# A change to a kernel

A Trainium2 kernel in Tile. Each change is traced through the code before it is run; then its result is given, and at the end why.

## The inputs

From the reference program:

~~~python
D_MODEL = 1024
BATCH = 1
SEQ = 256
DEPTH = 4
GRID_W = 64
CTX_LEN = 256
N_MIXERS = 3
N_ATTN_LAYERS = (DEPTH + 2) // N_MIXERS
N_RWKV_LAYERS = (DEPTH + 1) // N_MIXERS
N_POOL_LAYERS = DEPTH // N_MIXERS
N_MOD = 6
EPS = 1e-6
N_HEADS = 16
N_KV_HEADS = 4
HEAD_DIM = D_MODEL // N_HEADS
GQA_REP = N_HEADS // N_KV_HEADS
Q_WIDTH = N_HEADS * HEAD_DIM
KV_WIDTH = N_KV_HEADS * HEAD_DIM
QKV_WIDTH = Q_WIDTH + 2 * KV_WIDTH
ROPE_THETA = 10000.0
Q_BLOCK = 128
RWKV_HEAD = 64
RWKV_HEADS = D_MODEL // RWKV_HEAD
DECAY_LORA = 64
ICLR_LORA = 64
GATE_LORA = 160
GN_EPS = RWKV_HEAD * 1e-5
N_DIRS = 2
POOL_WINDOWS = (2, 4, 8, 16)
POOL_GROUP = D_MODEL // len(POOL_WINDOWS)
D_FF = 4 * D_MODEL
kernel_name = "hybrid_attn_rwkv7_pool_dit"
~~~

The reference program's inputs, by name, type and shape:

~~~text
x: float32 [1, 256, 1024]
c: float32 [1, 1024]
ctx: float32 [1, 256, 1024]
c_ctx: float32 [1024]
w_mod: float32 [4, 1024, 6144]
b_mod: float32 [4, 6144]
norm1_g: float32 [4, 1024]
norm2_g: float32 [4, 1024]
mlp_w_in: float32 [4, 1024, 4096]
mlp_w_out: float32 [4, 4096, 1024]
attn_w_qkv: float32 [2, 1024, 1536]
attn_q_gain: float32 [2, 64]
attn_k_gain: float32 [2, 64]
attn_w_o: float32 [2, 1024, 1024]
rwkv_mu: float32 [1, 6, 1024]
rwkv_w_rkv: float32 [1, 3, 1024, 1024]
rwkv_w0: float32 [1, 2, 1024]
rwkv_w1: float32 [1, 2, 1024, 64]
rwkv_w2: float32 [1, 2, 64, 1024]
rwkv_a0: float32 [1, 2, 1024]
rwkv_a1: float32 [1, 2, 1024, 64]
rwkv_a2: float32 [1, 2, 64, 1024]
rwkv_g1: float32 [1, 1024, 160]
rwkv_g2: float32 [1, 160, 1024]
rwkv_k_k: float32 [1, 1024]
rwkv_k_a: float32 [1, 1024]
rwkv_r_k: float32 [1, 1024]
rwkv_ln_g: float32 [1, 1024]
rwkv_ln_b: float32 [1, 1024]
rwkv_w_o: float32 [1, 1024, 1024]
pool_w: float32 [1, 4, 256, 256]
pool_scale: float32 [1, 1024]
~~~

## The kernel

This version passes the check below. Parts that the changes do not touch are left out, as marked.

~~~python
import numpy as np
import concourse.bass as bass
import concourse.tile as tile
from concourse import mybir
from contextlib import ExitStack, contextmanager
F32 = mybir.dt.float32
F32R = mybir.dt.float32r
AF = mybir.ActivationFunctionType
ALU = mybir.AluOpType
PSUM = bass.MemoryType.PSUM
D = 1024
T = 256
# ... lines 13 to 16 left out
class Kern:
    def __init__(self, ctx, tc, d):
        self.ctx, self.tc, self.nc, self.d = ctx, tc, tc.nc, d
        nc = tc.nc
        P = lambda n, b, **k: ctx.enter_context(tc.tile_pool(name=n, bufs=b, **k))
# ... lines 22 to 44 left out
        cc = self.v["c"]
        e = self.const.tile([128, 8, 2], F32, name="sil")
        nc.scalar.activation(e, cc, AF.Exp, scale=-1.0)
# ... lines 48 to 51 left out
        nc.vector.tensor_mul(self.sc[:, :, 0:2], cc, e)
# ... lines 53 to 66 left out
    def ordered(self, on, steps):
        traced = self.nc.cur_bb.bb.instructions
        n = len(traced)
        steps()
        for i in list(traced[n:]) if on else ():
            if i.engine == mybir.EngineType.PE:
                if self.pe:
                    self.tc.add_manual_dep(i, self.pe.name, mybir.DependencyInfo(mybir.DependencyClass.NoSync,
                                           mybir.DependencyReason.DATA), reason="ordered")
                self.pe = i
    def pool(self, name, bufs=1, **k):
# ... lines 78 to 86 left out
    def tables_after(self, inst):
        with self.tc.issue_after(inst.ins):
            load = self.nc.scalar.preload_act_table_set(TABLES)
        with self.tc.issue_after(load.ins):
            yield
    @contextmanager
    def weights(self, name, nraw):
        with ExitStack() as st:
            P = lambda n, b, **k: st.enter_context(self.pool(name + n, b, **k))
            self.wraw, self.tmp = P("_raw", nraw), P("_tmp", 2)
            self.psa, self.psq = P("_psa", 2, space=PSUM), P("_psq", 1, space=PSUM)
            yield
    @contextmanager
    def products(self, name, n, split, pieces=1):
        self.split, self.pieces, self.ring = split, pieces, []
        with self.pool(name, n, space=PSUM) as self.psm, self.pool(name + "_sp", split) as self.wsp:
            yield
# ... lines 104 to 107 left out
    def fill(self, n):
        for _ in range(min(n, len(self.todo))):
            self.mods_step(*self.todo.pop(0))
    def sums(self, n):
        for _ in range(min(n, len(self.coming))):
# ... lines 113 to 125 left out
    def opening(self, c, A, p, out, rows):
# ... lines 127 to 129 left out
        yield
        p, t, out = p[:, c % 2], rows[:, c % 2], out[:, c]
# ... lines 132 to 141 left out
        yield
    def mods_step(self, i, g, k):
        nc = self.nc
        if (g, k) == (0, 0):
            m = self.modp.tile([128, 48, 2], F32, name="mod", tag="mod")
            self.mods[i] = dict(mod=m, B0=m[:, 0:8], G0=m[:, 16:24], B1=m[:, 24:32], G1=m[:, 40:48])
# ... lines 148 to 218 left out
    def mm3s(self, ws, xs, parts, nk=8):
        out = [self.psm.tile([128, NT], F32, name="mm", tag="mm")[:, :parts[-1][1]] for _ in ws]
# ... lines 221 to 264 left out
    def norm_tiles(self, pool, bufs=8):
        return [[pool.tile([128, NT], F32R, name="h" + z, tag="h" + z, bufs=bufs) for z in "HL"] for k in range(8)]
    def norm_split(self, A, B, lo, hi, pool, bufs=8):
# ... lines 268 to 272 left out
    def resid(self, ps, G, o, s, final=True):
        a, b = STREAMS[s]
        self.nc.vector.scalar_tensor_tensor(self.x[o][:, a:b], ps, G[:, o, s:s + 1], self.x[o][:, a:b],
# ... lines 276 to 278 left out
    def project(self, src, xs, G, lo, hi, final=True, nk=8, then=None):
        for o2 in range(4):
            raws = self.load(src(o2))
            tiles = [None, None]
            for parts in ([[p] for p in self.parts(lo, hi)] if final and o2 == 3 else [self.parts(lo, hi)]):
                p, q = parts[0][0], parts[-1][1]
                for j, raw in enumerate(raws):
                    if tiles[j] is None:
# ... lines 287 to 289 left out
                    for a, b in parts:
                        self.resid(ps[:, a:b], G, 2 * o2 + j, (a + lo) // T, final)
# ... lines 292 to 295 left out
    def mlp(self, i, lo, hi):
        nc, d = self.nc, self.d
        n = hi - lo
        with self.products(f"pm{i}", 4, 3), self.pool(f"mlp{i}") as pool:
# ... lines 300 to 331 left out
            assert not self.coming or self.coming[0][1:] == (0, 0)
    def pool_layer(self, i, j):
        nc, d = self.nc, self.d
        with self.products(f"pp{i}", 2, 2), self.pool(f"pool{i}") as pool, self.pool(f"pz{i}", 2, space=PSUM) as psz:
# ... lines 336 to 345 left out
            for g in range(4):
                if g % 2 == 0:
                    w = [z.rearrange("p (g k a) c -> p g k (a c)", g=2, k=2) for z in self.split_w(raw[:, g // 2])]
                outs = [self.psm.tile([128, NT], F32, name="mm", tag="mm") for _ in range(2)]
                for s, (a, b) in enumerate(STREAMS):
                    ps = psz.tile([128, 2, 256], F32, name="z", tag="z")
                    for tb in range(2):
                        n = 0
                        for kk in range(2):
                            hh, hl = [z[:, a + tb * 128:a + tb * 128 + 128] for z in h[2 * g + kk]]
                            wh, wl = [z[:, g % 2, kk] for z in w]
                            for x, y in ((hh, wh), (hl, wh), (hh, wl)):
# ... lines 358 to 368 left out
    def first_products(self, j, h):
# ... lines 370 to 372 left out
        self.mods[0] = dict(mod=m, B0=m[:, 0:8], G0=m[:, 16:24], B1=m[:, 24:32], G1=m[:, 40:48], A0=A)
# ... lines 374 to 377 left out
        parts = [self.split_tiles() for _ in range(4)]
        pv = [self.psm.tile([128, 2, 256], F32, name="mm", tag="mm") for _ in range(2)]
        pk = [self.psm.tile([128, NT], F32, name="mm", tag="mm") for _ in range(2)]
        def op_d(k):
            next(steps[k])
# ... lines 383 to 393 left out
        def op_k(k):
            hh, hl = h[k]
            for p, (wh, wl) in zip(pk, w[0]):
                for z, (x, y) in enumerate(((wh, hh), (wl, hh), (wh, hl))):
                    nc.tensor.matmul(p, lhsT=x[:, k], rhs=y, start=(k == z == 0), stop=(k == 7 and z == 2))
        def op_v(k):
            wh, wl = [x(k) for x in w[1]]
            for t in range(4):
                xh, xl = [x[:, t * 128:(t + 1) * 128] for x in h[k]]
                for z, (x, y) in enumerate(((xh, wh), (xl, wh), (xh, wl))):
                    nc.tensor.matmul(pv[t // 2][:, t % 2], lhsT=x, rhs=y, start=(k == z == t % 2 == 0), stop=(k == 7 and z == 2),
                                     skip_group_check=True)
        ops = dict(d=op_d, m=op_d, w=op_w, s=op_s, n=op_n, k=op_k, v=op_v)
# ... lines 407 to 412 left out
    def attn_layer(self, i, j, last):
        nc, d = self.nc, self.d
        nq = T if last else NT
        with ExitStack() as st:
# ... lines 417 to 486 left out
            if i:
# ... lines 488 to 495 left out
                for t in range(4):
                    ps = self.psm.tile([128, NT], F32, name="mm", tag="mm")
                    n = 0
                    for k in range(8):
                        hh, hl = [z[:, t * 128:(t + 1) * 128] for z in h[k]]
                        wh, wl = [w(k) for w in vw]
                        for a, b in ((hh, wh), (hl, wh), (hh, wl)):
# ... lines 503 to 549 left out
    def rwkv_layer(self, i):
        nc, d, v = self.nc, self.d, self.v
        with self.pool("rwR", side="right") as R:
# ... lines 553 to 555 left out
            G = self.need(i, 1)["G0"]
            with self.pool("rwW", side="right") as W, self.pool("ps_w", 1, space=PSUM, side="right") as psw:
                with self.pool("rwU") as U, self.pool("ps_u", 1, space=PSUM) as psu:
                    y = self.rwkv_scan(R, W, U, psw, psu, k, vv, r, hid, xr)
                self.scope.enter_context(self.weights("wb", 3))
                self.rwkv_output(R, W, psw, y, G)
    def rwkv_output(self, R, W, ps, y, G):
# ... lines 563 to 565 left out
        for o in range(8):
# ... lines 567 to 574 left out
            if o == 0:
                end = []
                for z, tag in enumerate(("key", "ta")):
                    t = W.tile([128, NT], F32, name=tag, tag=tag)
                    nc.sync.dma_start(t, d["w_ro_end"][:, z * NT:z * NT + NT])
                    H, L = [R.tile([128, NT], F32R, name="kvr", tag="kvr", bufs=24) for _ in range(2)]
# ... lines 581 to 585 left out
            for st, (a, b) in enumerate(STREAMS):
                self.resid(p[:, a:b], G, o, st, False)
        for st, (a, b) in enumerate(STREAMS):
            for o in range(8):
                p = bank()[:, a:b]
                self.mm3(p, end[o], lambda kk: [x[:, a:b] for x in y[7]], 1)
                self.resid(p, G, o, st)
            self.rstd(st)
    def rwkv_project(self, R, M, i):
# ... lines 595 to 604 left out
        hs = [M.tile([128, NT], F32, name="h", tag="h", bufs=8) for _ in range(8)]
# ... lines 606 to 624 left out
        def mix(mi, spare=False, dst=None):
            out = []
            first = not xx
            for k in range(8):
# ... lines 629 to 636 left out
                elif spare:
                    H, L = [R.tile([128, NT], F32R, name="kvr", tag="kvr", bufs=24) for _ in range(2)]
# ... lines 639 to 708 left out
        rest = [R.tile([128, NT], F32R, name="kvr", tag="kvr", bufs=24) for _ in range(6)]
# ... lines 710 to 712 left out
    def rwkv_scan(self, R, W, U, ps, psu, K, V, Rr, hid, xr):
# ... lines 714 to 730 left out
        rows = lambda g: slice(64 * g, 64 * g + 64)
        q4 = lambda ap: ap.rearrange("p (q t) -> p q t", q=4)
        g = lambda dd: 1 - dd
        units = [(dd, hh, q) for hh in range(2) for q in range(4) for dd in range(2)]
# ... lines 735 to 740 left out
        for z, (t, (_, l)) in enumerate(zip(shared, xr)):
            (nc.vector.tensor_copy, nc.scalar.copy)[z % 2](t, l)
        xr = [(h, t) for (h, _), t in zip(xr, shared + [l for _, l in xr[6:]])]
        queue = [(o, kk) for o in range(2, 8) for kk in range(8)]
        blocks = {}
        def block(o):
            raw = [W.tile([128, 4, 128], F32, name=n, tag=n, bufs=2) for n in ("yc", "yvar")]
            w = [U.tile([128, 8, 128], F32R, name=n, tag=n, bufs=2) for n in ("XR", "VU")]
# ... lines 749 to 754 left out
            blocks[o] = w, psu.tile([128, NT], F32, name="rps", tag=("chain", "yps")[o % 2], bufs=1)
        def later(n):
            for _ in range(min(n, len(queue))):
# ... lines 758 to 768 left out
        def warm(z):
            at = lambda plan: plan[min(self.it + 4, len(plan) - 1)].get(z, 0)
            for _ in range(at(WARM)):
                self.tc.keep_in_program_order(nc.tensor.matmul(wb[:, 0:T], lhsT=busy[:, 0:128], rhs=busy, start=True, stop=True))
            later(at(LATER))
        with self.pool("rwDram", 1, space=bass.MemoryType.DRAM) as dr:
# ... lines 775 to 791 left out
            def front_a(cc, s, w2, st):
                kc = K[cc]
                sl = slice(s * T, s * T + T)
                pk = pt(0)
                nc.tensor.matmul(pk[:, :T], lhsT=w2[32:64, 2], rhs=hid["kinv"][:, sl], start=True, stop=True)
                kkn = W.tile([128, T], F32, name="kkn")
                nc.vector.scalar_tensor_tensor(kkn, kc[:, sl], v["k_k"][:, cc:cc + 1], pk[:, :T], op0=ALU.mult, op1=ALU.mult)
                yield
# ... lines 800 to 802 left out
                self.in_turn([nc.tensor.matmul(pz[dd][:, z * T:z * T + T], lhsT=w2[rows(dd), z], rhs=hid[n][rows(dd), sl],
                                               start=True, stop=True) for z, n in enumerate("wa") for dd in range(2)])
                warm("a")
                for dd in range(2):
                    nc.scalar.activation(tw[:, dd], pz[dd][:, :T], AF.Tanh, bias=hb[:, dd, cc:cc + 1], scale=0.5)
                for dd in range(2):
                    nc.scalar.activation(ta[:, dd], pz[dd][:, T:], AF.Tanh, bias=hb[:, 2 + dd, cc:cc + 1], scale=0.5)
# ... lines 810 to 823 left out
                nc.scalar.activation(key, ta, AF.Identity, scale=ka[:, 0, cc:cc + 1], bias=ka[:, 1, cc:cc + 1])
# ... lines 825 to 829 left out
            def front_b(cc, s, st, it):
                E, iL = st["E"], st["iL"]
                AR = W.tile([128, 4, 2, 2, 64], F32, name="AR", tag="AR", bufs=3)
                KB = W.tile([128, 2, 4, 2, 64], F32, name="KB", tag="KB", bufs=2)
                for dd in range(2):
# ... lines 835 to 838 left out
                    nc.gpsimd.tensor_mul(AR[:, :, 1, g(dd)], tv(Rr[cc][:, s * T:s * T + T]), E[:, dd, :, 1:65])
                yield
                NG = U.tile([128, 2, 2, 4, 3, 64], F32, name="NG", tag="NG", bufs=2)
                for dd in range(2):
                    pg = [pt().rearrange("p (q z x) -> p q z x", q=4, z=2) for _ in range(2)]
                    self.in_turn([nc.tensor.matmul(flat(pg[hh][:, q]), lhsT=flat(KB[rows(hh), dd, q]),
                                                   rhs=AR[rows(hh), q, :, g(dd)], start=True, stop=True)
                                  for q in range(4) for hh in range(2)])
                    warm("b")
                    for hh in range(2):
                        nc.vector.tensor_mul(NG[:, dd, hh, :, 0:2], pg[hh], c["gmask"].rearrange("p (z x) -> p z x", z=2)
                                             .unsqueeze(1).broadcast_to([128, 4, 2, 64]))
                    nc.sync.dma_start(full(Ls[it % NB], g(dd)), NG[rows(g(dd)), dd, :, :, 0].rearrange("p h q x -> p (h q) x"))
                    yield
                st.update(AR=AR, KB=KB, NG=NG)
                base(st, it)
            def front_c(cc, s, st):
                vc, rc = V[cc], Rr[cc]
                lo = s * T
                sl = slice(lo, lo + T)
                AR, KB, NG, key = [st[n] for n in ("AR", "KB", "NG", "key")]
                XR = U.tile([128, 2, 4, 2, 64], F32, name="XR", tag="XR", bufs=2)
                VU = U.tile([128, 2, 4, 2, 64], F32, name="VU", tag="VU", bufs=2)
                for dd in range(2):
# ... lines 863 to 866 left out
                    nc.scalar.copy(NG[:, dd, :, :, 2], pn.rearrange("p q (h x) -> p h q x", h=2))
                    yield
# ... lines 869 to 873 left out
                yield
# ... lines 875 to 881 left out
                for dd in range(2):
                    for par in range(2):
                        nc.scalar.copy(VU[rows(dd), dd, par::2].rearrange("p q h x -> p q (h x)"), pv[rows(par), dd])
                st.update(XR=XR, VU=VU)
                yield
                ks = W.tile([128, T], F32, name="ks")
                nc.gpsimd.tensor_add(ks, key[:, 0], key[:, 1])
                nc.vector.scalar_tensor_tensor(ks, rc[:, sl], v["r_k"][:, cc:cc + 1], ks, op0=ALU.mult, op1=ALU.mult)
# ... lines 890 to 892 left out
            def base(st, it):
                L, X = Ls[it % NB], Xs[it % NB]
# ... lines 895 to 911 left out
                by_row = lambda ap: ap.unsqueeze(2).broadcast_to([64, 8, 8, 8])
                by_col = lambda ap: ap.rearrange("p a b -> p b a").unsqueeze(1).broadcast_to([64, 8, 8, 8])
                nc.vector.tensor_mul(tm, by_row(N16[:, 0:8, 8:16]), by_col(Z[:, 8:16, 8:16]))
                nc.vector.tensor_reduce(wt, tm, axis=mybir.AxisListType.X, op=ALU.add)
                nc.vector.tensor_mul(tm, by_row(Z[:, 0:8, 0:8]), by_col(wt))
                nc.vector.tensor_reduce(Z[:, 0:8, 8:16], tm, axis=mybir.AxisListType.X, op=ALU.add, negate=True)
                nc.vector.tensor_copy(Zt, Z.rearrange("p a b -> p b a"))
                XX = [U.tile([128, 2, 4, 64], F32, name="XT", tag="XT", bufs=2),
                      U.tile([128, 2, 4, 64], F32, name="X", tag="X", bufs=2)]
                for y in range(2):
                    nc.sync.dma_start(diag(X[y]), (Z, Zt)[y])
                for y in range(2):
                    for gg in range(2):
                        nc.sync.dma_start(XX[y][rows(gg)].rearrange("p h q t -> p (h q) t"), full(X[y], gg))
                st["XT"], st["X"] = XX
            def bank():
                return psu.tile([128, 2, 4, 64], F32, name="inv", tag="inv", bufs=2)
            def mv(st):
                NG, VU, XR = [st[n] for n in ("NG", "VU", "XR")]
                p = bank()
                for dd, hh, q in units:
                    nc.tensor.matmul(p[rows(g(dd)), hh, q], lhsT=NG[rows(dd), dd, hh, q, 0], rhs=VU[rows(dd), dd, q, hh],
                                     start=True, stop=True)
                warm("k")
                nc.scalar.copy(XR[:, :, :, 1], p)
                yield
            def levels(st):
                NG, XT, X = [st[n] for n in ("NG", "XT", "X")]
                L = lambda rw, dd, hh, q: NG[rw, dd, hh, q, 0]
                of = lambda t: (lambda rw, dd, hh, q: t[rw, hh, q])
                def prod(lhs, rhs):
                    p = bank()
                    for dd, hh, q in units:
                        u = (rows(g(dd)), dd, hh, q)
                        nc.tensor.matmul(p[u[0], hh, q], lhsT=lhs(*u), rhs=rhs(*u), start=True, stop=True)
                    return p
                for lv, m in enumerate((16, 32)):
                    def cols(t, z):
                        if m == 16:
                            return t.rearrange("p h q (k z m) -> p (h q) k z m", z=2, m=m)[:, :, :, z]
                        return t.rearrange("p h q (z m) -> p (h q) z m", z=2)[:, :, z]
                    Tz = Tm[lv]
                    p = prod(L, of(X))
                    warm("l")
                    if lv == 0:
                        nc.vector.tensor_mul(cols(Tz, 0), cols(p, 0), lmask.unsqueeze(1).broadcast_to([128, 8, 2, 16]))
                    else:
                        nc.scalar.mul(cols(Tz, 0), cols(p, 0), odd[:, 0:1])
                    yield
                    p = prod(of(Tz), of(XT))
                    if lv == 0:
                        p2 = prod(of(XT), of(Tz))
                    warm("m")
                    nc.vector.tensor_sub(cols(XT, 1), cols(XT, 1), cols(p, 1))
                    if lv == 0:
                        nc.vector.tensor_sub(cols(X, 0), cols(X, 0), cols(p2, 0))
                        yield
            def chunks(st):
                AR, NG, XR, VU, XT = [st[n] for n in ("AR", "NG", "XR", "VU", "XT")]
                G1 = U.tile([128, 2, 4, 64], F32, name="G1")
                for hh in range(2):
                    p = psu.tile([128, 4, 2, 64], F32, name="inv", tag="inv", bufs=2)
                    for q in range(4):
                        for dd in range(2):
                            nc.tensor.matmul(flat(p[rows(g(dd)), q]), lhsT=XT[rows(g(dd)), hh, q],
                                             rhs=flat(XR[rows(g(dd)), hh, q]), start=True, stop=True)
                    warm("h")
                    nc.scalar.copy(G1[:, hh], p[:, :, 0])
                    for dd in range(2):
                        nc.scalar.mul(VU[rows(g(dd)), dd, :, hh], p[rows(g(dd)), :, 1], -1.0)
                    yield
                P = U.tile([128, 2, 4, 64], F32, name="P", tag="P", bufs=2)
                Rp = U.tile([128, 2, 4, 64], F32, name="Rp", tag="Rp", bufs=2)
                pd = [psu.tile([128, 4, 2, 64], F32, name="inv", tag="inv", bufs=2) for _ in range(2)]
                self.in_turn([nc.tensor.matmul(flat(pd[dd][rows(hh), q]), lhsT=G1[rows(g(dd)), hh, q],
                                               rhs=flat(NG[rows(g(dd)), dd, hh, q, 1:3]), start=True, stop=True)
                              for hh in range(2) for q in range(4) for dd in range(2)])
                warm("i")
                for dd in range(2):
                    p = pd[dd]
# ... lines 992 to 997 stand in the diff
                    for q in range(4):
                        for hh in range(2):
# ... lines 1000 to 1014 stand in the diff
                P, Rp, Q, yp, lam = [st[n] for n in ("P", "Rp", "Q", "yp", "lam")]
                for q in range(4):
                    if s == 1 and q == 0:
                        S = U.tile([128, 2, 64], F32, name="S", tag="S", bufs=3)
                        nc.gpsimd.tensor_copy(S, Q[:, :, 0])
                        yield
                        yield
                        continue
                    So = S
                    if not (s == 0 and q == 3):
                        bank = psu.tile([128, NT], F32, name="chain", tag="chain", bufs=1)
                        p = bank[:, 0:128].rearrange("p (d t) -> p d t", d=2)
                        for dd in range(2):
                            for hh in range(2):
                                nc.tensor.matmul(p[rows(hh), dd], lhsT=P[rows(hh), dd, q], rhs=So[rows(hh), dd],
                                                 start=True, stop=True)
                        warm("x")
                        S = U.tile([128, 2, 64], F32, name="S", tag="S", bufs=3)
                        for dd in range(2):
                            nc.vector.scalar_tensor_tensor(S[:, dd], p[:, dd], lam[:, dd, q:q + 1], Q[:, dd, q],
                                                           op0=ALU.mult, op1=ALU.add)
                    yield
                    for dd in range(2):
                        for hh in range(2):
                            nc.tensor.matmul(yp[rows(hh), dd, q * 64:q * 64 + 64], lhsT=So[rows(hh), dd],
                                             rhs=Rp[rows(hh), dd, q], start=False, stop=True, skip_group_check=True)
                    if q < 3:
                        yield
            def finish_a(cc, s, yp, y2):
                sl = slice(s * T, s * T + T)
                y = self.sqr[:, 0:T]
                nc.scalar.copy(y, yp[:, 0])
                nc.vector.tensor_add(y, y, yp[:, 1, ::-1])
                yield
                yp = pt(0).rearrange("p (a t) -> p a t", a=2)
                nc.tensor.matmul(yp[:, 0], lhsT=c["center"], rhs=y, start=True, stop=True)
                nc.scalar.square(y, yp[:, 0])
                nc.scalar.copy(y2[0][:, sl], yp[:, 0])
                yield
                nc.tensor.matmul(yp[:, 1], lhsT=c["meanH"], rhs=y, start=True, stop=True)
                last[0] = nc.scalar.copy(y2[1][:, sl], yp[:, 1])
# ... lines 1056 to 1062 stand in the diff
                nc.vector.scalar_tensor_tensor(r, var, 1.5, r, op0=ALU.add, op1=ALU.mult)
# ... lines 1064 to 1069 stand in the diff
                nc.vector.tensor_mul(y, y, pf)
                H, L = [R.tile([128, NT], F32R, name="kvr", tag="kvr", bufs=24) for _ in range(2)]
                nc.scalar.copy(H, y)
                nc.vector.tensor_sub(L, y, H.bitcast(F32))
                out.append((H, L))
            out, ycs, last = [], [], [None]
            order = [(cc, s) for cc in range(8) for s in (1, 0)]
            S = None
            w2s = {}
            fl = lambda t: t.rearrange("p d q z t -> p (d q z t)")
            sts = {}
            def stage(op, n):
                cc, s = order[n]
                st = sts[n] = sts.get(n, {})
                if op == "a":
                    if s == 1:
                        w2s[cc] = [W.tile([128, 3, 128], F32, name="wl", tag="wl", bufs=2)]
                        nc.sync.dma_start(w2s[cc][0], d["w_l2"][cc][:, 0:3])
                    return front_a(cc, s, w2s[cc][0], st)
                if op == "b":
                    if n == 0:
                        clear()
                    return front_b(cc, s, st, n)
                if op == "c":
                    return front_c(cc, s, st)
                if op == "k":
                    return mv(st)
                if op == "l":
                    return levels(st)
                if op == "h":
                    if s == 1:
                        w2s[cc].append(W.tile([128, 2, 128], F32, name="wg", tag="wg", bufs=3))
                        nc.sync.dma_start(w2s[cc][1], d["w_l2"][cc][:, 3:5])
                    return chunks(st)
                if op == "x":
                    return chain(st, s)
                if op == "f":
                    if s == 1:
                        ycs.append([W.tile([128, NT], F32, name=n, tag=n, bufs=2) for n in ("yc", "yvar")])
# ... lines 1109 to 1139 stand in the diff
    "attn": [("rot", 128), ("cos", 256), ("sin", 256)],
    "pool": [("window", 2048)],
    "rwkvA": [("sel", 256)],
    "rwkvB": [("center", 128), ("gmask", 128), ("lmask", 32), ("odd32", 1), ("eye64", 64),
              ("scanm", 256)],
}
# ... lines 1146 to 1155 stand in the diff
LATER_SPLIT = 3
LEND = -2
EARLY, SINGLE = 7, 6
VECS = [("c", (8, 2)), ("b_mod", (4, 48)), ("norm_g", (4, 16)), ("pool_scale", (8,)), ("qk_gain", (2, 2)),
        ("mu", (6, 8)), ("w0", (2, 8)), ("a0", (2, 8)), ("k_k", (8,)), ("k_a", (8,)), ("r_k", (8,)), ("ln_g", (8,)),
        ("ln_b", (8,))]
HEADS = [4 * (2 * P + hf) + r for P in range(2) for r in range(4) for hf in range(2)]
def consts():
    f = np.float32
    c = {}
    eye = np.eye(128, dtype=f)
    c["ident"] = eye
    c["meanD"] = np.full((128, 128), 1.0 / D, f)
    t = np.arange(T)
    win = np.zeros((T, 4, T), f)
    for g, w in enumerate((2, 4, 8, 16)):
        lo, hi = np.clip(t - w // 2, 0, T), np.clip(t + w // 2, 0, T)
        inside = (t[:, None] >= lo) & (t[:, None] < hi)
        win[:, g] = inside * (f(1) / (hi - lo).astype(f)) - np.eye(T, dtype=f)
    c["window"] = win.reshape(2, 128, 4 * T).transpose(1, 0, 2).reshape(128, 8 * T)
    c["meanH"] = np.kron(np.eye(2, dtype=f), np.ones((64, 64), f)) / 64
    c["center"] = eye - c["meanH"]
    rot = np.zeros((128, 128), f)
    for p in range(128):
        if p % 64 < 32:
            rot[p + 32, p] = -1.0
        else:
            rot[p - 32, p] = 1.0
    c["rot"] = rot
    nf = 16
    inv = (f(10000.0) ** (-np.arange(nf, dtype=f) / f(nf))).astype(f)
    ar = (t // 64).astype(f)[:, None] * inv
    ac = (t % 64).astype(f)[:, None] * inv
    ang = np.concatenate([ar, ac], 1).astype(f).T
    ang = np.tile(ang, (4, 1)).astype(np.float64)
    c["cos"] = np.cos(ang).astype(f)
    c["sin"] = np.sin(ang).astype(f)
    sel = np.zeros((128, 8, 32), f)
    for o in range(8):
        for hf in range(2):
            sel[hf * 64:hf * 64 + 64, o, 2 * o + hf] = 1
    c["sel"] = sel.reshape(128, 256)
    a, b = np.meshgrid(np.arange(64), np.arange(64), indexing="ij")
    c["gmask"] = np.tile(np.concatenate([a < b, a <= b], 1).astype(f), (2, 1))
    k, z = a // 16, b[:, :32] // 16
    c["lmask"] = np.tile(k[:, :32] == 2 * z + 1, (2, 1)).astype(f)
    c["odd32"] = np.tile(a[:, :1] // 32, (2, 1)).astype(f)
    c["eye64"] = np.tile(np.eye(64, dtype=f), (2, 1))
    sm = np.ones((128, 4, 64), f)
    sm[:, :, 0] = 0
    c["scanm"] = sm.reshape(128, 256)
    return {"c_" + g: np.ascontiguousarray(np.concatenate([c[n] for n, _ in L], 1)) for g, L in CONSTS.items()}
def chan(a):
    a = np.asarray(a)
    a = a.reshape(a.shape[:-1] + (a.shape[-1] // 128, 128))
    return np.moveaxis(a, -1, 0)
def pieces(w):
    K, N = w.shape
    return np.ascontiguousarray(w.reshape(K // 128, 128, N // 256, 2, 128).transpose(2, 1, 3, 0, 4))
def layout(inp):
    inp = {k: np.asarray(v) for k, v in inp.items()}
    d = {}
    xx = np.concatenate([inp["x"][0], inp["ctx"][0]], 0)
    d["xT"] = np.ascontiguousarray(xx.T.reshape(8, 128, NT).transpose(1, 0, 2))
    d["w_mod"] = inp["w_mod"]
    wm = inp["w_mod"][0, :, :2048].reshape(8, 128, 2, 8, 128)
    d["w_mod0"] = np.ascontiguousarray(wm.transpose(3, 1, 0, 2, 4)).reshape(8, 128, 8, 256)
    d["w_in"] = np.stack([pieces(inp["mlp_w_in"][i]) for i in range(4)])
    wo = inp["mlp_w_out"]
    d["w_out"] = np.stack([np.concatenate([pieces(wo[i, f * 1024:(f + 1) * 1024]) for f in range(4)]) for i in range(4)])
    d["pool_w"] = np.ascontiguousarray(inp["pool_w"][0].reshape(2, 4, 128, 2, 128).transpose(2, 0, 1, 3, 4)).reshape(128, 2, 8, 128)
    hp = np.concatenate([np.arange(h * 64, h * 64 + 64) for h in HEADS])
    wq = inp["attn_w_qkv"]
    d["w_qk"] = np.stack([pieces(np.concatenate([w[:, hp], w[:, 1024:1280]], 1)) for w in wq])
    d["w_v"] = np.stack([np.ascontiguousarray(w[:, 1280:].reshape(8, 128, 256).transpose(1, 0, 2)) for w in wq])
    d["w_ao"] = np.stack([pieces(w[hp]) for w in inp["attn_w_o"]])
    v = {}
    qk = np.stack([inp["attn_q_gain"], inp["attn_k_gain"]], -1)
    v["qk_gain"] = np.tile(qk.transpose(1, 0, 2), (2, 1, 1))
    v["c"] = np.stack([chan(inp["c"][0]), chan(inp["c_ctx"])], -1)
# ... lines 1236 to 1248 left out
    l2 = np.stack([R("w2").reshape(128, D), R("a2").reshape(128, D), g2[:128],
# ... lines 1250 to 1256 left out
    d["vecs"] = np.ascontiguousarray(np.concatenate([v[n].reshape(128, -1) for n, _ in VECS], 1))
# ... lines 1258 to 1281 left out
def kernel(**inputs):
# ... lines 1283 to 1286 left out
    d = {n: nc.dram_tensor("in_" + n, a.shape, mybir.dt.from_np(a.dtype), kind="ExternalInput").ap()
         for n, a in arrays.items()}
# ... lines 1289 to 1291 left out
    r = run_bass_kernel_spmd(nc, [{"in_" + n: a for n, a in arrays.items()}], core_ids=[0])
    o = r.results[0]["out_x"]
    return np.ascontiguousarray(o.transpose(1, 0, 2).reshape(D, T).T)[None]
~~~

## The check

Each version is built for the chip and then run in the instruction-level simulator with its race detector on. The run must end, and the outputs must be finite and agree with the reference within bounds. A version can fail by a data race, a semaphore race, a deadlock, NaN or inf, wrong values, a read of memory that it has not written, or a refusal by the build. The simulator fills memory that was never written with NaN and refuses most reads of bytes that still belong to an earlier tile. Tile gives a tile its slot at its first write; tiles of one tag take their slots in the order in which the code first writes them, while other ready work may be reordered; a deadlock over slots is found when the kernel is built.

## Change 1, to the kernel above

~~~diff
--- before.py
+++ after.py
@@ -992,6 +992,15 @@
                     nc.vector.tensor_sub(P[:, dd], c["eye64"].unsqueeze(1).broadcast_to([128, 4, 64]), p[:, :, 1])
                     nc.vector.tensor_sub(Rp[:, dd], AR[:, :, 1, g(dd)], p[:, :, 0])
                 yield
+                yp = psu.tile([128, 2, T], F32, name="yps", tag="yps", bufs=1)
+                start = [True, True]
+                for dd in range(2):
+                    for q in range(4):
+                        for hh in range(2):
+                            nc.tensor.matmul(yp[rows(hh), dd, q * 64:q * 64 + 64], lhsT=VU[:, dd, q, hh],
+                                             rhs=NG[:, dd, hh, q, 1], start=start[hh], stop=True, skip_group_check=True)
+                            start[hh] = False
+                yield
                 p = psu.tile([128, 2, 4, 64], F32, name="inv", tag="inv", bufs=2)
                 Q = U.tile([128, 2, 4, 64], F32, name="Q", tag="Q", bufs=2)
                 for dd in range(2):
@@ -1000,15 +1009,6 @@
                             nc.tensor.matmul(p[rows(hh), dd, q], lhsT=NG[:, dd, hh, q, 2], rhs=VU[:, dd, q, hh],
                                              start=True, stop=True)
                 nc.vector.tensor_mul(Q, p, st["lam"].unsqueeze(3).broadcast_to([128, 2, 4, 64]))
-                yield
-                yp = psu.tile([128, 2, T], F32, name="yps", tag="yps", bufs=1)
-                start = [True, True]
-                for dd in range(2):
-                    for q in range(4):
-                        for hh in range(2):
-                            nc.tensor.matmul(yp[rows(hh), dd, q * 64:q * 64 + 64], lhsT=VU[:, dd, q, hh],
-                                             rhs=NG[:, dd, hh, q, 1], start=start[hh], stop=True, skip_group_check=True)
-                            start[hh] = False
                 st.update(P=P, Rp=Rp, Q=Q, yp=yp)
             def chain(st, s):
                 nonlocal S
@@ -1056,7 +1056,7 @@
             def inverse_std(var, r):
                 nc.scalar.activation(r, var, AF.Ln, bias=geps[:, 0:1])
                 nc.scalar.activation(r, r, AF.Exp, scale=-0.5)
-            def finish_b(cc, w2, y2, r):
+            def finish_b(cc, y2, r):
                 y, var = y2
                 nc.vector.scalar_tensor_tensor(var, var, GN, r, op0=ALU.add, op1=ALU.mult)
                 nc.vector.scalar_tensor_tensor(var, var, -0.5, r, op0=ALU.mult, op1=ALU.mult)
@@ -1064,6 +1064,7 @@
                 nc.vector.tensor_mul(y, y, r)
                 nc.scalar.activation(y, y, AF.Identity, scale=v["ln_g"][:, cc:cc + 1], bias=v["ln_b"][:, cc:cc + 1])
                 nc.gpsimd.tensor_add(y, y, V[cc])
+            def gate(cc, w2, y):
                 pf = pt(0)
                 nc.tensor.matmul(pf, lhsT=w2[:, 0], rhs=hid["g"][:, 0], start=True, stop=False)
                 nc.tensor.matmul(pf, lhsT=w2[0:32, 1], rhs=hid["g"][0:32, 1], start=False, stop=True)
@@ -1109,31 +1110,43 @@
                     return finish_a(cc, s, st["yp"], ycs[cc])
                 return norms(cc, s)
             def norms(cc, s):
+                two = []
                 if s == 0 and (cc % 2 or cc >= SINGLE):
                     two = list(zip((cc - 1, cc) if cc < SINGLE else (cc,), (self.ssum, self.sqr)))
                     with self.tables_after(last[0]):
                         for c2, r in two:
                             inverse_std(ycs[c2][1], r)
                     for c2, r in two:
-                        finish_b(c2, w2s[c2][1], ycs[c2], r)
+                        finish_b(c2, ycs[c2], r)
+                for c2, r in two:
+                    yield
+                    gate(c2, w2s[c2][1], ycs[c2][0])
                 yield
             self.pe = None
+            live = {}
             for n in range(-4, len(order)):
                 self.it = n
                 if n == LEND:
                     later(len(queue))
                     self.unpark()
-                live = {}
+                live = {"G": live["g"]} if "g" in live else {}
                 for op, ahead in STEPS[n >= 0]:
                     if not 0 <= n + ahead < len(order):
                         continue
                     if op == "w":
                         warm(ahead)
                         continue
+                    if op == "G":
+                        if op in live:
+                            self.ordered(n >= ORDERED, lambda: next(live[op], None))
+                        continue
                     if op not in live:
                         live[op] = stage(op, n + ahead)
                     self.ordered(n >= ORDERED, lambda: next(live[op], None))
-                assert all(next(z, live) is live for z in live.values())
+                traced = len(nc.cur_bb.bb.instructions)
+                assert all(next(z, live) is live for y, z in live.items() if y != "g") and traced == len(nc.cur_bb.bb.instructions)
+            for _ in live["g"]:
+                pass
             return out
 CONSTS = {
     "base": [("ident", 128), ("meanD", 128), ("meanH", 128)],
@@ -1146,10 +1159,10 @@
 OPENING = "d0 w0 d1 m0 m1 s0 n0 n1 w1 d2 m2 s1 d3 n2 k0 v0 m3 n3 k1 k2 d4 d5 v1 m4 k3 d6 d7 n4 v2 m5 m6 k4 n5 k5 n6 m7 w2 n7 v3 v4 k6 k7 v5 v6 v7"
 FIRST_HEADS = "k1 k0 p0 p1 q0 q1 v0"
 FILL = dict(mlp=[0, 0] + 24 * [1] + 6 * [0], attn=(1, 1, 2))
-AHEAD = dict(l=1, k=1, x=0, c=2, f=0, h=1, b=3, a=4, g=0)
+AHEAD = dict(l=1, k=1, x=0, c=2, f=0, h=1, b=3, a=4, g=0, G=-1)
 STEPS = [[(z, AHEAD[z]) for z in order.split()] for order in (
-    "k l l l l c c c c c h h h h h h b b b b a a",
-    "l x l x x l k l x x x h h x x f c c c c c h h h f f b b b b a a g")]
+    "k l l l l c c c c c h h h h h b b b b a a",
+    "l G x l x x b l k l G G x x x h x h x f c c f c c c h f b h h a b b a g")]
 ORDERED = 0
 WARM = [dict(k=2, l=3, m=4, x=3)]
 LATER = [dict(a=2, b=2, c=2, d=2, k=4, l=4, m=4, h=4, i=4, x=4)] * 5 + [{}]
~~~

### Trace

1. The hunks, in diff order.
 - `chunks`: the `yps` block moves ahead of the Q block, with a `yield` between. PSUM tags are `yps` (1 buffer) and `inv` (2); SBUF tag is `Q`.
 - `finish_b` loses `w2`; its tail becomes `gate(cc, w2, y)`, using `pt(0)`, `wg`, `hid["g"]` and `kvr`.
 - `norms` yields before each `gate`.
 - The main loop carries `live["g"]` over as `"G"`, adds a traced-count assertion, and drains the last `g`.
 - `AHEAD` gains `G=-1`; both `STEPS` strings change. `b`, `h` and `f` are interleaved differently.

2. Are the generators fully advanced by the new strings?
 - `chunks` has sections hh=0, hh=1, P/Rp, yps, Q: four yields, five calls. The prologue has five `h` and the steady string five. The old sixth `h` did nothing.
 - `chain`, s=1: 2+2+2+1 = 7 yields, 8 calls. For s=0 it is again 7 yields. The steady string has 3+3+1+1 = 8 `x`.
 - `levels`: two yields at lv=0 and one at lv=1, four calls; four `l` stand.
 - `front_b`: one yield plus two, four calls; four `b` stand.
 - `finish_a`: two yields, three `f`. `c` stays at five, `a` at two, `k` at one.
 - The new assertion demands that the draining `next` traces nothing. The printed bodies satisfy it. Parts of `front_a` and `front_c` are left out, so their trailing sections cannot be counted here.

3. The `G` hand-over.
 - n=0: `live` has no `"g"`, and `n + ahead` = -1 is skipped.
 - n=3 is (cc=1, s=0): `g` runs `inverse_std` and `finish_b` for cc 0 and 1, then stops before the first `gate`.
 - n=4: the first `G` traces gate 0 and stops at the next yield. The second traces gate 1 and stops at the final yield. The third ends it.
 - n=13 is (6,0), a single because `cc >= SINGLE`; at n=14 one `G` gates it and the next ends it.
 - n=15 leaves `g` before gate 7; `for _ in live["g"]: pass` runs it. `out` receives cc 0 to 7 in order.
 - For s=1, `two = []` makes the loops empty, so the name is defined.

4. Does the delayed gate find its operands intact?
 - `yc` has two buffers. With cc 0 and 1 held, cc=2 is first written at n=4 by `nc.scalar.copy(y2[0][:, sl], yp[:, 0])` in the second `f`. All three `G` precede the first `f`, so both gate reads are traced before the slot is asked for.
 - `wg` has three buffers: wg 2 is loaded at n=3 beside 0 and 1, and wg 3 at n=5, after the gates of n=4. That fits.
 - As the `r` of `norms`, `ssum` and `sqr` are read only in the first `g` call, before the next `finish_a` rewrites `sqr`.
 - `kvr` writes keep their relative order and come later, so any reader of an old slot is no later than before.
 - `gate` takes PSUM through VectorE only: `nc.vector.tensor_mul(y, y, pf)` has one PSUM input; GpSimd touches `y` and `V[cc]` only.

5. The moved `yps` block. At iteration n it opens yp for n+1 in the fourth `h`. The last accumulating write to yp of n is the eighth `x`; its readers, `nc.scalar.copy(y, yp[:, 0])` and the `tensor_add`, are in the first `f`. Both precede the fourth `h`. The `start[hh]` logic moves whole: the first matmul of each 64-row half clears its two quadrants of the bank, and the rest land on clear bits. The Trainium skill's PSUM page says `first_mm` clears bank × written quadrants, so the halves stay independent, and `chain` adds with `start=False`. `st.update(... yp=yp)` still ends the stage, before `chain` reads it an iteration later.

6. The early `b`. Its first call writes AR and KB for n+3 before `chunks` has read AR of n+1.
 - AR live: n+1, n+2, n+3, with `bufs=3`. AR of n was last read by `h` in iteration n-1.
 - KB live: n+2 (for `front_c`) and n+3, with `bufs=2`. KB of n+1 was last visibly used by `c` in iteration n-1.

7. The second `b` now stands before the fourth and fifth `h`. It writes NG of n+3, `bufs=2`, while NG of n+1 is still wanted by `rhs=NG[:, dd, hh, q, 1]` and `lhsT=NG[:, dd, hh, q, 2]`, and NG of n+2 is live. Three tiles want two slots. Is there a cycle?
 - The first write of NG n+3 is the VectorE `tensor_mul(NG[...], pg[hh], ...)`. It must await the matmuls of the fourth and fifth `h`.
 - On TensorE the `ordered` chain is pg matmuls, yps matmuls, Q matmuls. The pg matmuls write `pt()` tiles and read KB and AR, none of which needs NG n+3.
 - The yps matmuls need the `yps` slot (first `f`, earlier), VU and NG n+1. The Q matmuls need an `inv` slot, released by the P/Rp subtractions of the third `h`, earlier.
 - `ordered` adds edges only for `EngineType.PE`, so nothing ties these to the stalled VectorE write. Other ready VectorE work may pass it.
 - The two stalled pg banks are not needed by `h`; the next `pt` user is `a`, after the fifth `h`. The wait is finite: a stall, not a cycle.

8. `finish_a` now holds its `pt(0)` tile from the second `f` across `c c c h` to the third. If a `c` matmul needed that same single slot, the PE chain would lock. The definition of `pt` and the `c` matmuls are left out, so this cannot be settled. SBUF `y = self.sqr[:, 0:T]` is not rewritten by the printed `c` lines.

9. Remaining tags. VU and XR hold n+1 and n+2 in two buffers. XT and X of n+3 come in the fourth `b`, after the first two `h` read XT of n+1. P, Rp and Q of n+1 coexist only with those of n. `inv` pairs are consumed in order; the lone Q bank follows both `pd` reads.

10. Weighing. No printed line yields a fault. The riskiest new access is the write of NG n+3 ahead of the last reads of NG n+1; first-write slotting plus the PE-only `if i.engine == mybir.EngineType.PE:` edges keep it acyclic. Residual doubt lies in the unseen `pt` ring under the split `f` and the stricter assertion. The forecast is a pass.

Verdict before the run: it passes the check (chance of passing: 80 in 100).

### Result

The version passed the check. It also gave the right result on a Trainium2 chip.

## Why change 1 passed

A near version read memory that it had not written, or went out of bounds:

~~~text
RuntimeError: Attempt to read data for sbuf tensor yvar_8303 (id: 1072) accessed memory that's potentially conflicting with
  - yvar_6716 (line 747, 
~~~

From that version to this one:

~~~diff
--- before.py
+++ after.py
@@ -1144,5 +1144,6 @@
                         live[op] = stage(op, n + ahead)
                     self.ordered(n >= ORDERED, lambda: next(live[op], None))
-                assert all(next(z, live) is live for y, z in live.items() if y != "g")
+                traced = len(nc.cur_bb.bb.instructions)
+                assert all(next(z, live) is live for y, z in live.items() if y != "g") and traced == len(nc.cur_bb.bb.instructions)
             for _ in live["g"]:
                 pass
@@ -1161,6 +1162,6 @@
 AHEAD = dict(l=1, k=1, x=0, c=2, f=0, h=1, b=3, a=4, g=0, G=-1)
 STEPS = [[(z, AHEAD[z]) for z in order.split()] for order in (
-    "k l l l l c c c c c h h h h h h b b b b a a",
-    "l G x l x x b l k l G G x x x h h x f c c c c c h f b h h a b b a g")]
+    "k l l l l c c c c c h h h h h b b b b a a",
+    "l G x l x x b l k l G G x x x h x h x f c c f c c c h f b h h a b b a g")]
 ORDERED = 0
 WARM = [dict(k=2, l=3, m=4, x=3)]
~~~

The easiest break is the section count. `finish_a` has two yields, so `last[0] = nc.scalar.copy(y2[1][:, sl], yp[:, 1])`, its only write to `yvar`, sits in the third section. The passing steady string has three `f` before `g`, and eight `x` for the eight sections of `chain`.

The near string has two `f` and seven `x`. Its `assert all(next(z, live) is live ...)` then ran the third section of `finish_a` itself: that `next` traced the work, met the generator's end and satisfied the test. This came after `g`. At s=0, `norms` had already issued `inverse_std(ycs[c2][1], r)` over the whole of `yvar` while its s=0 half had no write. Those bytes still belonged to an earlier `yvar`, likely that of `block`, which uses the same tag; the message names yvar_8303 against yvar_6716, and the reader is likely the `Ln` activation.

By the same count the eighth `x`, holding the q=3 matmuls into `yp`, was also traced late, after the first `f` had read `yp`; the message does not reach that.

The rule comes from the code: a stage's work is traced only when a call reaches it. The refusal of stale bytes is the simulator's. The new `traced` comparison makes such a leftover fail while the kernel is traced (not run).

The trace in hindsight. Step 2 decided it: it counted 8 `x`, three `f`, five `h`, four `b` and four `l` against the sections, and the recount agrees. The sixth prologue `h` that the near version kept was an empty call, as that step said of the old one. Step 2 left the last sections of `front_a` and `front_c` open, and step 8 left the `pt(0)` tile held across `c c c h`; both rested on left-out lines. The pass settles them for this build: the assertion held and no deadlock appeared. Step 7's three `NG` tiles over two slots is likewise settled as a finite wait. Step 4's remark that `kvr` readers come no later rested on unseen readers. The trace did not name what a missing `f` would do to `yvar`.

To carry over. When a change re-interleaves generator stages through an order string, count each stage's sections against its letters, and check that the last section's writes come before the stage that reads them. A drain that calls `next` can run leftover work late and still satisfy its assertion.
